# A change to a kernel

A Trainium2 kernel in Tile. Each change is traced through the code before it is run; then its result is given, and at the end why.

## The inputs

From the reference program:

~~~python
D_MODEL = 2048
BATCH = 1
SEQ = 512
DEPTH = 2
HEAD_DIM = 128
GRID_W = 64
NA_HEADS = 6
NA_WIN_H = 8
NA_WIN_W = 16
DN_HEADS = 6
DN_CONV = 5
DN_CHUNK = 64
MEM_HEADS = 4
MEM_LEN = 256
DIFF_HEADS = 6
DIFF_VDIM = 2 * HEAD_DIM
Q_BLOCK = 128
ROPE_THETA = 10000.0
EPS = 1e-6
N_EVEN = (DEPTH + 1) // 2
N_ODD = DEPTH // 2
NA_W = NA_HEADS * HEAD_DIM
DN_W = DN_HEADS * HEAD_DIM
MEM_W = MEM_HEADS * HEAD_DIM
DIFF_W = DIFF_HEADS * DIFF_VDIM
MIX_W = NA_W + DN_W + MEM_W
EVEN_IN = 4 * NA_W + 4 * DN_W + 4 * DN_HEADS + 2 * MEM_W
ODD_IN = 4 * DIFF_W + 2 * MEM_W
kernel_name = 'hybrid_grid_encoder_block'
_drawn_inputs = setup_inputs
def setup_inputs(seed: int = 0) -> dict:
    key = jax.random.key(seed)
    keys = iter(jax.random.split(key, 40))
    def nrm(shape, scale):
        return jax.random.normal(next(keys), shape, jnp.float32) * scale
    def gain(shape):
        return 1.0 + nrm(shape, 0.05)
    D = D_MODEL
    return {
        'x': nrm((BATCH, SEQ, D), 1.0),
        'mem': nrm((BATCH, MEM_LEN, D), 1.0),
        'mem_norm_g': gain((D,)),
        'e_ln_g': gain((N_EVEN, D)),
        'e_w_in': nrm((N_EVEN, D, EVEN_IN), D ** -0.5),
        'e_w_mem_kv': nrm((N_EVEN, D, 2 * MEM_W), D ** -0.5),
        'e_w_out': nrm((N_EVEN, MIX_W, D), MIX_W ** -0.5),
        'na_q_norm': gain((N_EVEN, HEAD_DIM)),
        'na_k_norm': gain((N_EVEN, HEAD_DIM)),
        'na_rpb': nrm((N_EVEN, NA_HEADS, 2 * NA_WIN_H - 1, 2 * NA_WIN_W - 1), 0.1),
        'dn_conv_w': nrm((N_EVEN, DN_CONV, 3 * DN_W), DN_CONV ** -0.5),
        'dn_a_log': jnp.log(jax.random.uniform(next(keys), (N_EVEN, 2, DN_HEADS), jnp.float32, 1.0, 16.0)),
        'dn_dt_bias': nrm((N_EVEN, 2, DN_HEADS), 0.1),
        'dn_out_norm': gain((N_EVEN, HEAD_DIM)),
        'e_mem_q_norm': gain((N_EVEN, HEAD_DIM)),
        'e_mem_k_norm': gain((N_EVEN, HEAD_DIM)),
        'o_ln_g': gain((N_ODD, D)),
        'o_w_in': nrm((N_ODD, D, ODD_IN), D ** -0.5),
        'o_w_mem_kv': nrm((N_ODD, D, 2 * MEM_W), D ** -0.5),
        'o_w_out': nrm((N_ODD, MIX_W, D), MIX_W ** -0.5),
        'df_q_norm': gain((N_ODD, HEAD_DIM)),
        'df_k_norm': gain((N_ODD, HEAD_DIM)),
        'df_lambda': nrm((N_ODD, 4, HEAD_DIM), 0.1),
        'df_subln': gain((N_ODD, DIFF_VDIM)),
        'o_mem_q_norm': gain((N_ODD, HEAD_DIM)),
        'o_mem_k_norm': gain((N_ODD, HEAD_DIM)),
    }
def setup_inputs(seed=0):
    import zlib
    import numpy as np
    out = dict(_drawn_inputs(seed))
    spreads = {}
    factors = {'mem_norm_g': 8.0,
     'na_q_norm': 8.0,
     'na_k_norm': 8.0,
     'na_rpb': 8.0,
     'dn_dt_bias': 8.0,
     'dn_out_norm': 2.832,
     'e_mem_q_norm': 8.0,
     'e_mem_k_norm': 8.0,
     'df_q_norm': 3.924,
     'df_k_norm': 3.598,
     'df_subln': 12.436,
     'o_mem_q_norm': 8.0,
     'o_mem_k_norm': 8.0}
    for name, (base, spread) in spreads.items():
        noise = np.random.default_rng([zlib.crc32(name.encode()), seed]).standard_normal(out[name].shape)
        drawn = base * np.exp(spread * noise) if base else spread * noise
        out[name] = __import__('jax').numpy.asarray(drawn.astype(out[name].dtype))
    for name, factor in factors.items():
        out[name] = (out[name] * factor).astype(out[name].dtype)
    return out
~~~

## The kernel

This version passes the check below. Parts that the changes do not touch are left out, as marked.

~~~python
import math
from contextlib import ExitStack
import concourse.bass as bass
import concourse.tile as tile
from concourse import mybir
from concourse._compat import with_exitstack
F32 = mybir.dt.float32
F32R = mybir.dt.float32r
AF = mybir.ActivationFunctionType
ALU = mybir.AluOpType
AX = mybir.AxisListType
P = 128
D = 2048
KT = D // P
T = 512
TT = T // P
M = 256
HD = 128
EPS = 1e-6
SCALE = HD ** -0.5
GW = 64
ROWS = T // GW
LAM_INIT = 0.8 - 0.6 * math.exp(-0.3 * 1)
NEG = -1.0e30
BIG = 3.0e38
RPBX = 47
VEC = {}
# ... lines 28 to 33 left out
NVEC = _o
CST = {}
_o = 0
for _n, _w in (("ident", 128), ("ones", 128), ("tri_f", 128), ("tri_b", 128),
               ("mx_f", 128), ("mx_b", 128), ("mn_f", 128), ("mn_b", 128), ("colmask", 256)):
    CST[_n] = (_o, _w)
    _o += _w
NCST = _o
LEVELS = (16, 32)
def _r(a, n):
    return list(range(a, a + n))
NA_COLS = [_r(h * 128, 128) + _r(768 + h * 128, 128) + _r(1536 + h * 128, 128) + (_r(6144, 24) if h == 0 else [])
           for h in range(6)]
DN_COLS = [[_r(3072 + i * 768 + h * 128, 128) for i in range(3)] for h in range(6)]
E_GATE = [_r(6680 + h * 128, 128) for h in range(4)] + [_r(2304 + h * 128, 128) for h in range(6)] + \
         [_r(5376 + h * 128, 128) for h in range(6)]
E_GATE_MIX = [12, 13, 14, 15] + list(range(12))
O_QK = [_r(h * 256, 256) + _r(1536 + h * 256, 256) for h in range(6)]
O_V = [_r(3072 + p * 512, 512) for p in range(3)]
O_GATE = [_r(6656 + h * 128, 128) for h in range(4)] + [_r(4608 + h * 128, 128) for h in range(12)]
O_GATE_MIX = [12, 13, 14, 15] + list(range(12))
def _kpu(n):
    return 8 if n == 128 else 4 if n == 256 else 2
# ... lines 57 to 73 left out
class WStream:
    def __init__(self, nc, pool, aps, copy, vec):
        self.nc, self.pool, self.aps, self.copy, self.vec = nc, pool, aps, copy, vec
        self.items = plan()
        self.at = 0
# ... lines 79 to 88 left out
        self.between, self.after = [], []
    def pieces(self, unit, w):
        n = 2 if unit < 1 else 1
        return [slice(i * w // n, (i + 1) * w // n) for i in range(n)]
    def load(self, upto):
        while self.loaded < min(upto, len(self.todo)):
            src, o, w = self.todo[self.loaded]
            raw = self.pool.tile([P, w], F32, tag="wr", bufs=RAW_BUFS, name="wr")
            dram = self.aps[src][o:o + P * w].rearrange("(p f) -> p f", p=P)
            for c in self.pieces(self.loaded, w):
                self.nc.sync.dma_start(raw[:, c], dram[:, c])
                if self.loaded < 1 and self.between:
                    self.between.pop(0)()
            self.raw[self.loaded] = raw
            self.loaded += 1
    def make(self, upto):
        while self.made < min(upto, len(self.todo)):
# ... lines 106 to 108 left out
            hi = self.pool.tile([P, w], F32R, tag="wh", bufs=SPLIT_BUFS, name="wh")
            lo = self.pool.tile([P, w], F32R, tag="wl", bufs=SPLIT_BUFS, name="wl")
            for c in self.pieces(self.made, w):
                self.copy(hi[:, c], raw[:, c])
                if self.after and c.start == 0:
                    self.after.pop(0)()
                self.vec.tensor_tensor(lo[:, c], raw[:, c], hi[:, c].bitcast(F32), op=ALU.subtract)
            self.ready[self.made] = (hi, lo)
            self.made += 1
    def width(self):
        return len(self.items[self.at][1])
    def ks(self):
        n = len(self.items[self.at][1])
        self.at += 1
        kpu = _kpu(n)
        for k0 in range(0, KT, kpu):
            u = self.unit
            self.unit += 1
            self.make(u + SPLIT_BUFS)
            self.load(u + SPLIT_BUFS + RAW_BUFS)
            hi, lo = self.ready.pop(u)
            for i in range(kpu):
                yield k0 + i, hi[:, i * n:(i + 1) * n], lo[:, i * n:(i + 1) * n]
ORDER = {"eo": E_GATE_MIX, "oo": O_GATE_MIX}
NW2 = 34
RAW_BUFS = 3
SPLIT_BUFS = 3
MANUAL = {mybir.EngineType.PE}
class Clock:
    def __init__(self):
        self.t = {"pe": 0.0, "vec": 0.0, "act": 0.0, "pool": 0.0}
        self.ready = {}
        self.due = 0.0
    def on(self, e, ns, outs, ins):
        t = self.t[e]
        for a in ins:
            t = max(t, self.ready.get(a.tensor.name, 0.0))
        t += ns
        if e != "dma":
            self.t[e] = t
        t += HOP
        for a in outs:
            self.ready[a.tensor.name] = t
        self.due = max(self.due, t)
    def dma(self, o, i, ns=7000.0):
        self.t["dma"] = 0.0
        self.on("dma", ns, [o], [i])
class Timed:
    def __init__(self, eng, clock, name, base, per):
        self.eng, self.clock, self.name, self.base, self.per = eng, clock, name, base, per
    def __getattr__(self, op):
        f = getattr(self.eng, op)
        def call(*a, **k):
            n = 1
            for d in (a[1] if op == "tensor_reduce" else a[0]).shape[1:]:
                n *= d
            ns = self.base + self.per * n
            if k.get("op") == ALU.pow:
                ns = 230.0 + 165.0 * n
            outs = [a[0]] + ([k["accum_out"]] if "accum_out" in k else []) + (
                [a[7]] if op == "tensor_tensor_reduce" else [])
            ins = [x for x in list(a[1:]) + list(k.values()) if hasattr(x, "tensor")]
            self.clock.on(self.name, ns, outs, ins)
            return f(*a, **k)
        return call
class Lanes:
    def __init__(self, n, clock):
        self.q = [[] for _ in range(n)]
        self.clock = clock
    def add(self, lane, *gens):
        self.q[lane].append([[g, self.clock.due] for g in gens])
    def step(self):
        c = self.clock
        for q in self.q:
            if q:
                for e in list(q[0]):
                    if e[1] + LAG > c.t["pe"]:
                        continue
                    c.due = 0.0
                    if next(e[0], None) is None:
                        q[0].remove(e)
                    e[1] = c.due
                if not q[0]:
                    q.pop(0)
    def force(self):
        self.clock.t["pe"] += 500.0
        self.step()
    def idle(self):
        return not any(self.q)
SLOT = 350
GS = 1
LAG = 200.0
HOP = 120.0
@with_exitstack
def tile_hybrid(ctx: ExitStack, tc: tile.TileContext, xT, memT, we, wo, wek, wok, weo, woo, vecs, rows, rpb,
                cst, lvl, rope, out):
    nc = tc.nc
    clock = Clock()
    vec = Timed(nc.vector, clock, "vec", 75.0, 1.05)
    pool_e = Timed(nc.gpsimd, clock, "pool", 150.0, 2.2)
    act = Timed(nc.scalar, clock, "act", 180.0, 0.83).activation
    def mm(o, lhsT, rhs, start, stop):
        n = 1
        for d in rhs.shape[1:]:
            n *= d
        clock.on("pe", max(n / 2.4, 106.0) if rhs.dtype == F32R else max(4 * n / 2.4, 100.0), [o], [lhsT, rhs])
        nc.tensor.matmul(o, lhsT, rhs, start=start, stop=stop)
    const = ctx.enter_context(tc.tile_pool(name="const", bufs=1))
    wpool = ctx.enter_context(tc.tile_pool(name="wpool", bufs=3))
    hl = ctx.enter_context(tc.tile_pool(name="hl", bufs=17))
    wk = ctx.enter_context(tc.tile_pool(name="wk", bufs=NW2))
    sm = ctx.enter_context(tc.tile_pool(name="sm", bufs=12))
    dram = ctx.enter_context(tc.tile_pool(name="dram", bufs=1, space=bass.MemoryType.DRAM))
    psA = ctx.enter_context(tc.tile_pool(name="psA", bufs=8, space=bass.MemoryType.PSUM))
# ... lines 223 to 225 left out
    def w2(dt=F32):
        return wk.tile([P, 512], dt, tag="w2", name="w2")
    def hl2():
        return hl.tile([P, 512], F32R, tag="hi", name="hi"), hl.tile([P, 512], F32R, tag="lo", name="lo")
    def small(n, name="s"):
        return sm.tile([P, 24], F32, tag="s", name=name, bufs=40)[:, 0:n]
    def tile_s(name):
        return wk.tile([P, P], F32, tag="s", name=name, bufs=10)
    def pb():
        return psA.tile([P, 512], F32, tag="pa", name="pa")
    def v3(ap, t):
        return ap.rearrange("p (t d) -> p t d", t=t)
    def bc(ap, n):
        return ap.unsqueeze(2).to_broadcast([ap.shape[0], ap.shape[1], n])
    vt = const.tile([P, NVEC], F32, name="vt")
    nc.scalar.dma_start(vt, vecs)
    ct = const.tile([P, NCST], F32, name="ct")
    def V(n, i=0, w=1):
        o, _ = VEC[n]
        return vt[:, o + i:o + i + w]
    def C(n):
        o, w = CST[n]
        return ct[:, o:o + w]
    ident, ones = C("ident"), C("ones")
    mhalf = const.tile([P, 24], F32, name="mhalf")
    nc.gpsimd.memset(mhalf, -0.5)
    early = const.tile([P, 1], F32, name="early")
    act(early, mhalf[:, 0:1], AF.Copy)
    warm = w2()
    nc.vector.memset(warm, 0.0)
    wps = pb()
    for i in range(3):
        nc.tensor.matmul(wps, warm[:, 0:P], warm, start=True, stop=True)
    def rsqrt(o, i):
        n = 1
        for s in i.shape[1:]:
            n *= s
        e = mhalf[:, 0:n]
        if len(i.shape) == 3:
            e = e.rearrange("p (a b) -> p a b", a=i.shape[1])
        pool_e.tensor_tensor(o, i, e, op=ALU.pow)
    def transpose(o, i, idn=None):
        clock.on("pe", 109.0, [o], [i])
        nc.tensor.transpose(o, i, ident if idn is None else idn)
    def copy(o, i, scale=1.0):
        act(o, i, AF.Copy, bias=0.0, scale=scale)
    def dma(o, i):
        clock.dma(o, i)
        nc.scalar.dma_start(o, i)
    W = WStream(nc, wpool, {"e": we, "o": wo, "ek": wek, "ok": wok, "eo": weo, "oo": woo}, copy, vec)
    def split(hi, lo, src, g):
        copy(hi, src, g)
        vec.scalar_tensor_tensor(lo, src, g, hi.bitcast(F32), op0=ALU.mult, op1=ALU.subtract)
    def split1(hi, lo, src):
        copy(hi, src)
        vec.tensor_tensor(lo, src, hi.bitcast(F32), op=ALU.subtract)
    def split_ps(ps, n):
        hi, lo = w2(F32R), w2(F32R)
        split1(hi[:, 0:n], lo[:, 0:n], ps[:, 0:n])
        return hi, lo
    def token_rstd(acc, n, name):
        ps = pb()
        for t in range(n):
            mm(ps[:, t:t + 1], acc[:, t * P:(t + 1) * P], ones[:, 0:1], start=True, stop=True)
        rstd = const.tile([P, n], F32, name=name)
        r2d = const.tile([P, n], F32, name=name + "2")
        ms = small(n)
        vec.tensor_scalar(ms, ps[:, 0:n], 1.0 / D, EPS, op0=ALU.mult, op1=ALU.add)
        rsqrt(rstd, ms)
        vec.scalar_tensor_tensor(r2d, rstd, 1.0 / HD, rstd, op0=ALU.mult, op1=ALU.mult)
        return rstd, r2d
    def bcast_cols(cols):
        ps = pb()
        for t in range(TT):
            mm(ps[:, t * P:(t + 1) * P], cols[t].to_broadcast([P, P]), ident, start=True, stop=True)
        return ps
    def rstd_rows(rstd):
        ps = bcast_cols([rstd[:, t:t + 1] for t in range(TT)])
        full = const.tile([P, 512], F32, name="rB")
        half = const.tile([P, 512], F32, name="rhB")
        vec.tensor_copy(full, ps)
        copy(half, full, 0.5)
        return full, half
    def sumsq_add(acc, src, first, w=512):
        if first:
            act(acc, src, AF.Square)
            return
        sq = w2()[:, 0:w]
        act(sq, src, AF.Square)
        vec.tensor_tensor(acc, acc, sq, op=ALU.add)
    def run(gen):
        while True:
            try:
                next(gen)
            except StopIteration as e:
                clock.due = 0.0
                return e.value
            lanes.step()
    def chunk(hi, lo, nt, hook=None):
# ... lines 325 to 328 left out
        done = 0
        for k, wh, wl in W.ks():
            if hook is not None and k + 2 < KT:
                hook(k + 2)
# ... lines 333 to 342 left out
    def group(hi, lo, order=range(KT), hook=None):
        ps = pb()
        for i, wh, wl in W.ks():
            k = order[i]
            if hook is not None:
                hook(i)
            mm(ps, wh, hi[k], start=(i == 0), stop=False)
            mm(ps, wh, lo[k], start=False, stop=False)
            mm(ps, wl, hi[k], start=False, stop=(i == KT - 1))
            if i % GS == GS - 1 and i < KT - 1:
                yield
        return ps
    def evac(i, o, src):
        if i % 2:
            vec.tensor_copy(o, src)
        else:
            copy(o, src)
    def head_scale(raws, nh, r2d, rstd):
        nt = len(raws)
        sv = small(nt * nh).rearrange("p (t h) -> p t h", t=nt)
        for t in range(nt):
            sq = w2()[:, 0:nh * HD]
            act(sq, raws[t][:, 0:nh * HD], AF.Square)
            vec.tensor_reduce(sv[:, t, :], sq.rearrange("p (h d) -> p h d", h=nh), AX.X, ALU.add)
        s1 = small(nt * nh).rearrange("p (t h) -> p t h", t=nt)
        vec.tensor_tensor(s1, sv, bc(r2d, nh), op=ALU.mult)
        vec.tensor_scalar(s1, s1, EPS, None, op0=ALU.add)
        s2 = small(nt * nh).rearrange("p (t h) -> p t h", t=nt)
        rsqrt(s2, s1)
        s3 = small(nt * nh).rearrange("p (t h) -> p t h", t=nt)
        vec.tensor_tensor(s3, s2, bc(rstd, nh), op=ALU.mult)
        return s3
    def scale_heads(raw, s, nh):
        r = raw[:, 0:nh * HD].rearrange("p (h d) -> p h d", h=nh)
        vec.tensor_tensor(r, r, bc(s, HD), op=ALU.mult)
    def transposed(parts, g):
        ps = pb()
        n = len(parts) * P
        for i, a in enumerate(parts):
            transpose(ps[:, i * P:(i + 1) * P], a)
        hi, lo = w2(F32R), w2(F32R)
        split(hi[:, 0:n], lo[:, 0:n], ps[:, 0:n], g)
        return hi, lo
    def mm3(o, lh, ll, rh, rl, start=True, stop=True):
        mm(o, lh, rh, start=start, stop=False)
        mm(o, lh, rl, start=False, stop=False)
        mm(o, ll, rh, start=False, stop=stop)
# ... lines 390 to 392 left out
    def fetch_x():
        raw = w2()
        nc.sync.dma_start(raw, xT[:, len(xraw), :])
        xraw.append(raw)
    late = []
    summed = []
    def sum_x():
        sumsq_add(acc0[0], late.pop(0), not summed)
        summed.append(1)
    def load_x(k):
        raw = xraw[k]
        hi, lo = hl2()
        split(hi, lo, raw, V("e_ln", k))
        if k == 0:
            acc0.append(const.tile([P, 512], F32, tag="acc", name="acc"))
        late.append(raw)
        if k >= 9:
            sum_x()
        xh.append(hi)
        xl.append(lo)
    mhi, mlo = [], []
    macc = const.tile([P, M], F32, name="macc")
    mraw = []
    def fetch_mem():
        raw = w2()
        nc.sync.dma_start(raw, memT[:, 2 * len(mraw):2 * len(mraw) + 2, :])
        mraw.append(raw)
    def load_mem(j):
        raw = mraw[j]
        hi, lo = w2(F32R), w2(F32R)
        for i in range(2):
            s = slice(i * M, (i + 1) * M)
            split(hi[:, s], lo[:, s], raw[:, s], V("mem_ln", 2 * j + i))
            sumsq_add(macc, raw[:, s], j == 0 and i == 0, M)
            mhi.append(hi[:, s])
            mlo.append(lo[:, s])
    mem_spill = dram.tile([P, 4, 512], F32, name="mem_spill")
    mstat = []
    def mem_kv(layer):
        gk = V("emk" if layer == 0 else "omk")
        def hi_(k, t):
            return mhi[k][:, t * P:(t + 1) * P]
        def lo_(k, t):
            return mlo[k][:, t * P:(t + 1) * P]
# ... lines 437 to 470 left out
        for t in range(2):
# ... lines 472 to 475 left out
            else:
                r = w2()
                copy(r, banks[t], mrstd[:, t:t + 1])
                nc.scalar.dma_start(mem_spill[:, 2 + t, :], r)
        return kts, vs
    mem_kv1 = []
    def reload_mem():
        raws = []
        for i in range(4):
            r = w2()
            dma(r, mem_spill[:, i, :])
            raws.append(r)
        yield 1
        for r in raws:
            hi, lo = w2(F32R), w2(F32R)
            split1(hi, lo, r)
            mem_kv1.append((hi, lo))
            yield 1
    def mem_attention(xh, xl, rs, gq, kv, keep, hook=None):
# ... lines 495 to 505 left out
        def head(h):
            qh, ql = transposed([raws[t][:, h * P:(h + 1) * P] for t in range(TT)], gq)
            yield 1
            kh, kl = kts[h // 2]
            ks = slice((h % 2) * M, (h % 2 + 1) * M)
            pss = [pb(), pb()]
            for t in range(TT):
                qs = slice(t * P, (t + 1) * P)
                mm3(pss[t // 2][:, (t % 2) * M:(t % 2 + 1) * M], qh[:, qs], ql[:, qs], kh[:, ks], kl[:, ks])
            nm, l, rl = small(4), small(4), small(4)
            for pr in range(2):
                mx = small(2)
                vec.tensor_reduce(mx, v3(pss[pr], 2), AX.X, ALU.max)
                vec.tensor_scalar(nm[:, 2 * pr:2 * pr + 2], mx, -SCALE, None, op0=ALU.mult)
            ps_ = [w2(), w2()]
            for t in range(TT):
                c = slice((t % 2) * M, (t % 2 + 1) * M)
                act(ps_[t // 2][:, c], pss[t // 2][:, c], AF.Exp, bias=nm[:, t:t + 1], scale=SCALE,
                    accum_out=l[:, t:t + 1])
            vec.reciprocal(rl, l)
            for t in range(TT):
                c = slice((t % 2) * M, (t % 2 + 1) * M)
                vec.tensor_scalar(ps_[t // 2][:, c], ps_[t // 2][:, c], rl[:, t:t + 1], None, op0=ALU.mult)
            yield 1
# ... lines 530 to 538 left out
            po = pb()
            hs = slice(h * P, (h + 1) * P)
            for pr in range(2):
                ph, pl = pts[pr]
# ... lines 543 to 546 left out
            f = w2()
            copy(f, po)
            yield 1
            keep(12 + h, f)
        for h in range(4):
            lanes.add(1, head(h))
    def gates(xh, xl, rows, order, mix, parked=()):
        for i in order:
# ... lines 555 to 560 left out
            th = w2()
            act(th, z, AF.Tanh)
            vec.scalar_tensor_tensor(z, th, 1.0, z, op0=ALU.add, op1=ALU.mult)
            lanes.step()
# ... lines 565 to 570 left out
    def out_proj(mix, order, consume):
        mh, ml = [None] * KT, [None] * KT
        def make(i):
            k = order[i]
            mh[k], ml[k] = hl2()
            split1(mh[k], ml[k], mix[k])
        for j in range(KT):
            consume(j, run(group(mh, ml, order, make if j == 0 else None)))
    mix = [None] * KT
    st0 = []
    mix_d = dram.tile([P, KT, T], F32, name="mix_d")
    parked = {}
    def keep(i, f):
        if i in (5, 10, 11):
            mix[i] = f
        else:
            nc.sync.dma_start(mix_d[:, i, :], f)
            parked[i] = mix_d[:, i, :]
    def rs0():
        while late:
            sum_x()
        st0.extend(token_rstd(acc0[0], TT, "rstd0"))
        return st0
    def xs(k, t):
        return xh[k][:, t * P:(t + 1) * P]
    def xsl(k, t):
        return xl[k][:, t * P:(t + 1) * P]
    ba_d = dram.tile([T, 24], F32, name="ba_d")
    def na_head(h, hook=None):
# ... lines 600 to 603 left out
        if h == 0:
            for t in range(TT):
                b = small(24)
                copy(b, banks[t][:, 384:408], rstd[:, t:t + 1])
                dma(ba_d[t * P:(t + 1) * P, :], b)
        two = [w2(), w2()]
# ... lines 610 to 615 left out
    def na_task(h, raws, vh, vl, xb):
# ... lines 617 to 625 left out
        vec.scalar_tensor_tensor(tb[:, 0:256], xb[:, 0:256], 1.0 / SCALE, C("colmask"), op0=ALU.mult, op1=ALU.add)
        copy(tb[0:64, 256:512], xb[0:64, 256:512], 1.0 / SCALE)
        yield 1
        pss = [pb(), pb()]
        ps_ = [w2(), w2()]
        blocks = []
        for i in range(3):
            qs = slice(64 + 128 * i, 192 + 128 * i)
            ks = slice(128 * i, 128 * i + 256)
            blocks.append((i // 2, slice((i % 2) * M, (i % 2 + 1) * M), P, qs, ks, slice(0, 256)))
        for j in range(2):
            qs = slice(448 * (1 - j), 448 * (1 - j) + 64)
            ks = slice(384 * (1 - j), 384 * (1 - j) + 128)
            blocks.append((1, slice(256 + j * P, 256 + (j + 1) * P), 64, qs, ks, slice(256 + j * P, 384 + j * P)))
        for b, c, n, qs, ks, bs in blocks:
            mm3(pss[b][0:n, c], qh[:, qs], ql[:, qs], kh[:, ks], kl[:, ks])
        nm, l, rl = small(5), small(5), small(5)
        nc.gpsimd.memset(l, 1.0)
        for i, (b, c, n, qs, ks, bs) in enumerate(blocks):
            vec.tensor_tensor_reduce(ps_[b][0:n, c], pss[b][0:n, c], tb[0:n, bs], -SCALE, BIG, ALU.add, ALU.min,
                                     nm[0:n, i:i + 1])
        for i, (b, c, n, qs, ks, bs) in enumerate(blocks):
            a = ps_[b][0:n, c]
            act(a, a, AF.Exp, bias=nm[0:n, i:i + 1], scale=-1.0, accum_out=l[0:n, i:i + 1])
        vec.reciprocal(rl, l)
        for i, (b, c, n, qs, ks, bs) in enumerate(blocks):
            a = ps_[b][0:n, c]
            vec.tensor_scalar(a, a, rl[0:n, i:i + 1], None, op0=ALU.mult)
# ... lines 654 to 665 left out
        po = pb()
        first = True
        for vv, a_, b_ in ((vh, ah, bh), (vh, al_, bl), (vl, ah, bh)):
            v0, v1, v2, v3_ = (vv[:, i * P:(i + 1) * P] for i in range(4))
            last = vv is vl
            mm(po[:, 0:192], v0, a_[:, 0:192], start=first, stop=False)
            mm(po[:, 192:448], v2, b_[:, 0:256], start=False, stop=False)
            mm(po[:, 64:320], v1, a_[:, 192:448], start=False, stop=False)
            if first:
                mm(po[:, 320:448], v3_, b_[:, 256:384], start=False, stop=False)
                mm(po[:, 448:512], v3_, b_[:, 384:448], start=False, stop=False)
            else:
                mm(po[:, 320:512], v3_, b_[:, 256:448], start=False, stop=last)
            first = False
        f = w2()
        copy(f, po)
        yield 1
        keep(h, f)
    NH = 12
    ba = const.tile([P, TT, 24], F32, name="ba")
    def g3(name):
        return const.tile([P, TT, NH], F32, name=name)
    G, sG, nekb, ekd, ege, bet = g3("G"), g3("sG"), g3("nekb"), g3("ekd"), g3("ege"), g3("bet")
    def load_ba():
        bd = ba_d.rearrange("(c r) f -> r c f", r=8)
        for t in range(TT):
            for j in range(2):
                dma(ba[j * 64:(j + 1) * 64, t, :], bd[2 * t + j])
    g_d = dram.tile([NH * T], F32, name="g_d")
    def delta_gates():
        load_ba()
        yield 1
        def t24(name):
            return const.tile([P, TT, 24], F32, name=name)
        yb, ab, uu, du, ru = t24("yb"), t24("ab"), t24("uu"), t24("du"), t24("ru")
        vec.tensor_copy(yb[:, :, 0:12], ba[:, :, 0:12])
        vec.tensor_tensor(yb[:, :, 12:24], ba[:, :, 12:24], V("dtb", 0, 12).unsqueeze(1).to_broadcast([P, TT, 12]),
                          op=ALU.add)
        vec.scalar_tensor_tensor(ab, yb, -1.0, yb, op0=ALU.mult, op1=ALU.max)
        act(ab, ab, AF.Exp, scale=-1.0)
        vec.tensor_scalar(uu, ab, 1.0, None, op0=ALU.add)
        vec.tensor_scalar(du, uu, -1.0, None, op0=ALU.add)
        vec.tensor_tensor(du, ab, du, op=ALU.subtract)
        vec.reciprocal(ru, uu)
        vec.tensor_tensor(du, du, ru, op=ALU.mult)
        act(uu, uu, AF.Ln)
        vec.tensor_tensor(uu, uu, du, op=ALU.add)
        lnb, gg = g3("lnb"), g3("gg")
        vec.scalar_tensor_tensor(lnb, yb[:, :, 0:12], 0.0, uu[:, :, 0:12], op0=ALU.min, op1=ALU.subtract)
        vec.scalar_tensor_tensor(gg, yb[:, :, 12:24], 0.0, uu[:, :, 12:24], op0=ALU.max, op1=ALU.add)
        ea = const.tile([P, 12], F32, name="ea")
        act(ea, V("al", 0, 12), AF.Exp)
        vec.tensor_scalar(ea, ea, -1.0, None, op0=ALU.mult)
        vec.tensor_tensor(gg, gg, ea.unsqueeze(1).to_broadcast([P, TT, NH]), op=ALU.mult)
        yield 1
        gps = pb()
        gf = gg.rearrange("p t h -> p (t h)")
        mm(gps[:, 0:48], C("tri_f"), gf, start=True, stop=True)
        mm(gps[:, 48:96], C("tri_b"), gf, start=True, stop=True)
        mm(gps[:, 96:144], ones, gf, start=True, stop=True)
        gv = gps[:, 0:144].rearrange("p (k t h) -> p k t h", k=3, t=TT)
        vec.tensor_copy(G[:, :, 0:6], gv[:, 0, :, 0:6])
        vec.tensor_copy(G[:, :, 6:12], gv[:, 1, :, 6:12])
        vec.tensor_tensor(sG, G, lnb, op=ALU.add)
        vec.tensor_tensor(ekd, gv[:, 2], G, op=ALU.subtract)
        act(ege, gv[:, 2], AF.Exp)
        act(ekd, ekd, AF.Exp)
        act(nekb, sG, AF.Exp)
        vec.tensor_scalar(nekb, nekb, -1.0, None, op0=ALU.mult)
        act(bet, lnb, AF.Exp)
        gt = tile_s("gt")[:, 0:48]
        pool_e.tensor_copy(gt.rearrange("p (h t) -> p t h", t=TT), G)
        yield 1
        gps = pb()
        transpose(gps[0:48, 0:P], gt)
        gr = tile_s("gr")
        copy(gr[0:48, :], gps[0:48, 0:P])
        yield 1
        dma(g_d.rearrange("(h c) -> h c", c=P), gr[0:48, :])
        yield 1
    cw = const.tile([P, 90], F32, name="cw")
    vec.tensor_scalar(cw, V("conv", 0, 90), 0.5, None, op0=ALU.mult)
    pads = [const.tile([P, 516], F32, tag=f"pad{i}", name=f"pad{i}") for i in range(3)]
    for pdt in pads:
        nc.gpsimd.memset(pdt[:, 0:2], 0.0)
        nc.gpsimd.memset(pdt[:, 514:516], 0.0)
    def dn_conv(b, i):
        h = b.h
        ps = run(group(xh, xl))
        pd = pads[i]
        vec.tensor_tensor(pd[:, 2:514].rearrange("p (r c) -> p c r", r=8), ps.rearrange("p (c r) -> p c r", r=8),
                          rows0[0].rearrange("p (c r) -> p c r", r=8), op=ALU.mult)
        lanes.add(3, dn_taps(b, i))
    def dn_taps(b, i):
# ... lines 760 to 766 left out
        th = w2()
        act(th, c, AF.Tanh)
        yield 1
        vec.scalar_tensor_tensor(c, th, 1.0, c, op0=ALU.add, op1=ALU.mult)
        yield 1
        b.qkv.append(c)
    def mm4(lh, rh):
        ps = pb()
        for c in range(TT):
            s = slice(c * P, (c + 1) * P)
            mm(ps[:, s], lh[:, s], rh[:, s], start=True, stop=True)
        return ps
    def tr4(src):
        ps = pb()
        for c in range(TT):
            s = slice(c * P, (c + 1) * P)
            transpose(ps[:, s], src[:, s])
        return ps
    def cm(m):
        return m.unsqueeze(1).to_broadcast([P, TT, P])
    class Box:
        pass
    CS = 129 * P
    a_d = [dram.tile([2 * TT * CS], F32, name=f"a_d{i}") for i in range(2)]
    x_d = [dram.tile([2 * TT * CS], F32, name=f"x_d{i}") for i in range(2)]
    def rows_ap(t, d):
        return bass.AP(tensor=t.tensor, offset=t.offset + d * TT * CS, ap=[[P, P], [CS, TT], [1, P]])
    def blocks_ap(t):
        return bass.AP(tensor=t.tensor, offset=t.offset, ap=[[16 * 129, 64], [P, 16], [1, 16]])
    def zero_scratch():
        z = w2()
        nc.gpsimd.memset(z, 0.0)
        for x in x_d:
            for d in range(2):
                nc.sync.dma_start(rows_ap(x, d), v3(z, 4))
    eye16 = const.tile([64, 256], F32, name="eye16")
    def make_eye():
        nc.gpsimd.memset(eye16, 0.0)
        nc.gpsimd.memset(eye16[:, 0:256:17], 1.0)
    def dn_head(h):
        b = Box()
        b.h, b.oacc, b.started, b.left, b.n = h, None, False, 2, [None, None]
        b.a, b.qk, b.qd, b.inv = [], [], [], None
        b.qkv = []
        for i in range(3):
            dn_conv(b, i)
        lanes.add(2, dn_prep(b))
        lanes.add(4, *[dn_levels(b, d) for d in range(2)])
        lanes.add(0, *[dn_rec(b, d, d * 6 + h) for d in range(2)])
    def dn_prep(b):
        while len(b.qkv) < 3:
            yield 1
        rows_ = []
        for d in range(2):
            r = w2()
            dma(r, bass.AP(tensor=g_d.tensor, offset=g_d.offset + (d * 6 + b.h) * T, ap=[[0, P], [1, T]]))
            rows_.append(r)
        b.q, b.k, b.v = b.qkv
        sq = w2()
        act(sq, b.q, AF.Square)
        kps = tr4(b.k)
        sk = w2()
        act(sk, kps, AF.Square)
        ks = small(4)
        vec.tensor_reduce(ks, v3(sk, 4), AX.X, ALU.add)
        vec.tensor_scalar(ks, ks, EPS, None, op0=ALU.add)
        rk = small(4)
        rsqrt(rk, ks)
        b.kt = w2()
        vec.tensor_tensor(v3(b.kt, 4), v3(kps, 4), bc(rk, P), op=ALU.mult)
        yield 1
        vps = tr4(b.v)
        b.vt = w2()
        copy(b.vt, vps)
        qs = pb()
        for t in range(TT):
            mm(qs[:, t:t + 1], sq[:, t * P:(t + 1) * P], ones[:, 0:1], start=True, stop=True)
        rq = small(4)
        vec.tensor_scalar(rq, qs[:, 0:4], EPS, None, op0=ALU.add)
        b.rq = small(4)
        rsqrt(b.rq, rq)
        vec.tensor_scalar(b.rq, b.rq, SCALE, None, op0=ALU.mult)
        kps = tr4(b.kt)
        b.kT = w2()
        copy(b.kT, kps)
        yield 1
        kkp = mm4(b.kT, b.kT)
        kk = w2()
        copy(kk, kkp)
        kqp = mm4(b.kT, b.q)
        kq = w2()
        copy(kq, kqp)
        yield 1
        ad, xd = a_d[b.h % 2], x_d[b.h % 2]
        At = [None, None]
        for d in range(2):
            hd, n = d * 6 + b.h, "fb"[d]
            R = rows_[d]
            A = w2()
            for t in range(TT):
                s = slice(t * P, (t + 1) * P)
                vec.scalar_tensor_tensor(A[:, s], R[:, s], sG[:, t, hd:hd + 1], C("mx_" + n), op0=ALU.subtract,
                                         op1=ALU.max)
            act(A, A, AF.Exp, scale=-1.0)
            pool_e.tensor_tensor(A, A, kk, op=ALU.mult)
            b.a.append(A)
            qk = w2()
            for t in range(TT):
                s = slice(t * P, (t + 1) * P)
                vec.scalar_tensor_tensor(qk[:, s], R[:, s], G[:, t, hd:hd + 1], C("mn_" + n), op0=ALU.subtract,
                                         op1=ALU.min)
            act(qk, qk, AF.Exp)
            qd = w2()
            act(qd, R, AF.Exp)
            yield 1
            if d == 0:
                At[0] = A
            else:
                aps = tr4(A)
                At[1] = w2()
                copy(At[1], aps)
                yield 1
            dma(rows_ap(ad, d), v3(At[d], 4))
            pool_e.tensor_tensor(qk, qk, kq, op=ALU.mult)
            pool_e.tensor_tensor(qd, qd, b.q, op=ALU.mult)
            b.qk.append(qk)
            b.qd.append(qd)
        yield 1
        g, x = w2()[0:64, 0:256], w2()[0:64, 0:256]
        dma(g.rearrange("p (i j) -> p i j", i=16), blocks_ap(ad))
        pool_e.tensor_copy(x, eye16)
        x3 = x.rearrange("p (j c) -> p c j", c=16)
        yield 1
        for i in range(1, 16):
            tmp = w2()[0:64, 0:i * i].rearrange("p (c j) -> p c j", c=i)
            row = g[:, 16 * i:16 * i + i].unsqueeze(1).to_broadcast([64, i, i])
            vec.tensor_tensor(tmp, row, x3[:, 0:i, 0:i], op=ALU.mult)
            vec.tensor_reduce(x[:, 16 * i:16 * i + i], tmp, AX.X, ALU.add, negate=True)
        xt = w2()[0:32, 0:256]
        copy(xt.rearrange("p (j i) -> p i j", i=16), x[0:32, :].rearrange("p (i j) -> p i j", i=16))
        yield 1
        blocks = blocks_ap(xd)
        for rows_s, src in ((slice(0, 32), xt), (slice(32, 64), x[32:64, :])):
            dma(blocks[rows_s], src.rearrange("p (i j) -> p i j", i=16))
        yield 1
        inv = []
        for d in range(2):
            r = w2()
            dma(v3(r, 4), rows_ap(xd, d))
            inv.append(r)
        yield 1
        b.inv = inv
    def dn_levels(b, d):
        while len(b.a) <= d:
            yield 1
        A = b.a[d]
        def half(a, s, other):
            return a.rearrange("p (k two s) -> p k two s", two=2, s=s)[:, :, (1 - d) ^ other, :]
        def dense(a, s, o):
            copy(o.rearrange("p (k s) -> p k s", s=s), half(a, s, 1))
            return o
        Ad = []
        at = w2()
        Ad.append(dense(A, 16, at[:, 0:256]))
        yield 1
        Ad.append(dense(A, 32, at[:, 256:512]))
        Ad.append(dense(A, 64, w2()[:, 0:256]))
        while b.inv is None:
            yield 1
        N = b.inv[d]
        for li, s in enumerate((16, 32, 64)):
            Nd = dense(N, s, w2()[:, 0:256])
            pps = pb()
            for i in range(2):
                c = slice(i * P, (i + 1) * P)
                mm(pps[:, c], Ad[li][:, c], half(N[:, i * 2 * P:(i + 1) * 2 * P], s, 0), start=True, stop=True)
            yield 1
            mps = pb()
            for i in range(2):
                c = slice(i * P, (i + 1) * P)
                transpose(mps[:, c], Nd[:, c])
            Mm = w2()
            copy(Mm[:, 0:256], mps[:, 0:256])
            Pm = w2()
            vec.tensor_tensor(v3(Pm[:, 0:256], 2), v3(pps[:, 0:256], 2),
                              lv[:, li, :].unsqueeze(1).to_broadcast([P, 2, P]), op=ALU.mult)
            yield 1
            nps = pb()
            for i in range(2):
                c = slice(i * P, (i + 1) * P)
                mm(nps[:, c], Mm[:, c], Pm[:, c], start=True, stop=True)
            vec.tensor_tensor(half(N, s, 0), half(N, s, 0), nps[:, 0:256].rearrange("p (k s) -> p k s", s=s),
                              op=ALU.subtract)
            yield 1
        b.n[d] = N
    def dn_rec(b, d, hd):
        while b.n[d] is None:
            yield 1
        N, qk, qd = b.n[d], b.qk[d], b.qd[d]
        if b.oacc is None:
            b.oacc = pb()
        S = None
        order = list(range(TT) if d == 0 else range(TT - 1, -1, -1))
        for i, c in enumerate(order):
            s = slice(c * P, (c + 1) * P)
            r = tile_s("vb")
            copy(r, b.vt[:, s], bet[:, c, hd:hd + 1])
            yield 1
            if S is not None:
                kps = pb()
                mm(kps[:, 0:P], b.kT[:, s], S, start=True, stop=True)
                mm(b.oacc[:, s], qd[:, s], S, start=not b.started, stop=False)
                b.started = True
                vec.scalar_tensor_tensor(r, kps[:, 0:P], nekb[:, c, hd:hd + 1], r, op0=ALU.mult, op1=ALU.add)
                yield 1
            vps = pb()
            mm(vps[:, 0:P], N[:, s], r, start=True, stop=True)
            vn = tile_s("vn")
            if i < TT - 1:
                vd = tile_s("vd")
                copy(vd, vps[:, 0:P], ekd[:, c, hd:hd + 1])
            vec.tensor_copy(vn, vps[:, 0:P])
            yield 1
            if i < TT - 1:
                sps = pb()
                mm(sps[:, 0:P], b.kt[:, s], vd, start=True, stop=True)
                S2 = tile_s("S")
                if S is None:
                    copy(S2, sps[:, 0:P])
                else:
                    vec.scalar_tensor_tensor(S2, S, ege[:, c, hd:hd + 1], sps[:, 0:P], op0=ALU.mult, op1=ALU.add)
                S = S2
            mm(b.oacc[:, s], qk[:, s], vn, start=not b.started, stop=(b.left == 1 and i == TT - 1))
            b.started = True
        b.left -= 1
        if b.left == 0:
            lanes.add(0, dn_finish(b))
    def dn_finish(b):
        oacc = b.oacc
        sq = w2()
        act(sq, oacc, AF.Square)
        os_ = small(4)
        vec.tensor_reduce(os_, v3(sq, 4), AX.X, ALU.add)
        s2 = small(4)
        vec.tensor_tensor(s2, b.rq, b.rq, op=ALU.mult)
        vec.scalar_tensor_tensor(os_, os_, 1.0 / HD, s2, op0=ALU.mult, op1=ALU.mult)
        vec.tensor_scalar(os_, os_, EPS, None, op0=ALU.add)
        so = small(4)
        rsqrt(so, os_)
        vec.tensor_tensor(so, so, b.rq, op=ALU.mult)
        o = w2()
        vec.tensor_tensor(v3(o, 4), v3(oacc, 4), bc(so, P), op=ALU.mult)
        yield 1
        ops = tr4(o)
        f = w2()
        copy(f.rearrange("p (c r) -> p c r", r=8), ops.rearrange("p (r c) -> p c r", r=8), V("dn_on"))
        yield 1
        keep(6 + b.h, f)
    W.between = [fetch_x, fetch_x]
    for i in range(3):
        W.load(i + 1)
        if i > 0:
            fetch_x()
            fetch_x()
    nc.scalar.dma_start(ct, cst)
    while len(xraw) < KT:
        fetch_x()
    load_x(0)
    W.after = [lambda: load_x(1)]
    def kv0():
        for _ in range(8):
            fetch_mem()
        na_head(0, lambda k: load_mem(k - 2) if k < 10 else None)
        lanes.add(2, delta_gates())
        return mem_kv(0)
# ... lines 1042 to 1044 left out
    def bcast_task(rstd, out):
        out.extend(rstd_rows(rstd))
        yield 1
# ... lines 1048 to 1050 left out
    lv = const.tile([P, 3, P], mybir.dt.bfloat16, tag="lv", name="lv")
# ... lines 1052 to 1064 left out
    while not lanes.idle():
        lanes.force()
    lp = small(2)
    lam4 = V("lam", 0, 4).rearrange("p (a b) -> p a b", b=2)
    vec.tensor_tensor(lp, lam4[:, :, 0], lam4[:, :, 1], op=ALU.mult)
    lps = pb()
    mm(lps[:, 0:2], ones, lp, start=True, stop=True)
    le = small(2)
    act(le, lps[:, 0:2], AF.Exp)
    nlam = const.tile([P, 1], F32, name="nlam")
    vec.tensor_tensor(nlam, le[:, 1:2], le[:, 0:1], op=ALU.subtract)
    vec.tensor_scalar(nlam, nlam, -LAM_INIT, None, op0=ALU.add)
    sub = const.tile([P, 2], F32, name="sub")
# ... lines 1078 to 1082 left out
    for i in range(2):
        ta = const.tile([P, TT, HD], F32, tag=f"pad{i}", name=f"ta{i}")
        tb_ = const.tile([P, TT, HD], F32, tag=("pad2", "lv")[i], name=f"tb{i}")
        g1 = rw[:, i * 128:i * 128 + 64].unsqueeze(1).to_broadcast([P, TT, 64])
        g2 = rw[:, i * 128 + 64:i * 128 + 128].unsqueeze(1).to_broadcast([P, TT, 64])
        c3, s3 = v3(cs[:, 0:256], TT), v3(cs[:, 256:512], TT)
        vec.tensor_tensor(ta[:, :, 0:64], c3, g1, op=ALU.mult)
        vec.tensor_tensor(ta[:, :, 64:128], c3, g2, op=ALU.mult)
# ... lines 1091 to 1093 left out
    x1_d = dram.tile([P, KT, T], F32, name="x1_d")
    xh, xl = [], []
    acc1 = const.tile([P, 512], F32, tag="acc", name="acc1")
    def to_x1(j, ps):
        xr = w2()
        nc.sync.dma_start(xr, xT[:, j, :])
        f = w2()
        vec.tensor_tensor(f, ps, xr, op=ALU.add)
        nc.sync.dma_start(x1_d[:, j, :], f)
        sumsq_add(acc1, f, j == 0)
        hi, lo = hl2()
        split(hi, lo, f, V("o_ln", j))
        xh.append(hi)
        xl.append(lo)
# ... lines 1108 to 1111 left out
    def rs1():
        st1.extend(token_rstd(acc1, TT, "rstd1"))
        return st1
    def kv1():
        while len(mem_kv1) < 4:
            lanes.force()
        return mem_kv1[0:2], mem_kv1[2:4]
    mix1_d = dram.tile([P, KT, T], F32, name="mix1_d")
    parked1 = {}
    def keep1(i, f):
        if 8 <= i < 12:
            mix1[i] = f
        else:
            nc.sync.dma_start(mix1_d[:, i, :], f)
            parked1[i] = mix1_d[:, i, :]
# ... lines 1127 to 1130 left out
    def ys(k, t):
        return xh[k][:, t * P:(t + 1) * P]
    def ysl(k, t):
        return xl[k][:, t * P:(t + 1) * P]
# ... lines 1135 to 1154 left out
    def diff_head(h):
# ... lines 1156 to 1163 left out
        if h % 2 == 0:
            banks = run(chunk(ys, ysl, 4))
            pair.clear()
            for t in range(TT):
                vh, vl = w2(F32R), w2(F32R)
                split(vh, vl, banks[t], rstd1[:, t:t + 1])
                pair.append((vh, vl))
        c = slice((h % 2) * 256, (h % 2 + 1) * 256)
        lanes.add(1, diff_task(h, raws, [(vh[:, c], vl[:, c]) for vh, vl in pair], go))
    def diff_task(h, raws, vhs, go):
        while not go:
            yield 1
        qk = [None] * 4
        for i in (0, 2, 1, 3):
            qk[i] = split_ps(tr4_cols(raws, i), 512)
            if i in (2, 3):
                yield 1
        def scores(t):
            qs = slice(t * P, (t + 1) * P)
            nm, ls, rl = small(2), small(2), small(2)
            pss, pm = [], []
            for m in range(2):
# ... lines 1186 to 1203 left out
        def turn(p):
            return split_ps(tr4(p), 512)
# ... lines 1206 to 1237 left out
    def tr4_cols(raws, i):
        ps = pb()
        for t in range(TT):
            transpose(ps[:, t * P:(t + 1) * P], raws[t][:, i * P:(i + 1) * P])
        return ps
# ... lines 1243 to 1245 left out
    def to_out(j, ps):
        xr = w2()
        nc.sync.dma_start(xr, x1_d[:, j, :])
        o = w2()
        vec.tensor_tensor(o, ps, xr, op=ALU.add)
        nc.sync.dma_start(out[:, j, :], o)
    out_proj(mix1, O_GATE_MIX, to_out)
def _layout(inputs):
# ... lines 1254 to 1256 left out
    def fm(a):
        return np.ascontiguousarray(a.T.reshape(KT, P, a.shape[0]).transpose(1, 0, 2))
# ... lines 1259 to 1273 left out
    def put(n, a):
        o, w = VEC[n]
        vecs[:, o:o + w] = a
# ... lines 1277 to 1292 left out
    r, rk = np.arange(8)[:, None, None], np.arange(8)[None, None, :]
    def bias(first, rows_, cols):
        a_, b_ = np.arange(rows_)[:, None, None, None], np.arange(cols)[None, None, :, None]
        return rp[:, 7 - r[None] + rk[None], first - a_ + b_].reshape(6, rows_ * 8, cols * 8)
# ... lines 1297 to 1307 left out
    def put(n, a):
        o, w = CST[n]
        c[:, o:o + w] = a
# ... lines 1311 to 1332 left out
_INS = ["xT", "memT", "we", "wo", "wek", "wok", "weo", "woo", "vecs", "rows", "rpb", "cst", "lvl", "rope"]
def kernel(**inputs):
# ... lines 1335 to 1342 left out
    for name in _INS:
        a = laid[name]
        arrays[f"in_{name}_dram"] = a
        args.append(nc.dram_tensor(f"in_{name}_dram", a.shape, _mybir.dt.from_np(a.dtype), kind="ExternalInput").ap())
    args.append(nc.dram_tensor("out_0_dram", (P, KT, T), F32, kind="ExternalOutput").ap())
# ... lines 1348 to 1354 left out
~~~

## The check

Each version is built for the chip and then run in the instruction-level simulator with its race detector on. The run must end, and the outputs must be finite and agree with the reference within bounds. A version can fail by a data race, a semaphore race, a deadlock, NaN or inf, wrong values, a read of memory that it has not written, or a refusal by the build. The simulator fills memory that was never written with NaN and refuses most reads of bytes that still belong to an earlier tile. Tile gives a tile its slot at its first write; tiles of one tag take their slots in the order in which the code first writes them, while other ready work may be reordered; a deadlock over slots is found when the kernel is built.

## Change 1, to the kernel above

~~~diff
--- before.py
+++ after.py
@@ -179,7 +179,7 @@
         self.q[lane].append([[g, self.clock.due] for g in gens])
     def step(self):
         c = self.clock
-        for q in self.q:
+        for q in self.q[:1] + self.q[2:] + self.q[1:2]:
             if q:
                 for e in list(q[0]):
                     if e[1] + LAG > c.t["pe"]:
@@ -692,6 +692,7 @@
             for j in range(2):
                 dma(ba[j * 64:(j + 1) * 64, t, :], bd[2 * t + j])
     g_d = dram.tile([NH * T], F32, name="g_d")
+    nG = []
     def delta_gates():
         load_ba()
         yield 1
@@ -727,6 +728,11 @@
         vec.tensor_copy(G[:, :, 0:6], gv[:, 0, :, 0:6])
         vec.tensor_copy(G[:, :, 6:12], gv[:, 1, :, 6:12])
         vec.tensor_tensor(sG, G, lnb, op=ALU.add)
+        vec.tensor_scalar(gg, G, -1.0, None, op0=ALU.mult)
+        nG.append(gg)
+        for n_, op_ in (("mx_f", ALU.is_lt), ("mn_f", ALU.is_gt)):
+            o_ = CST[n_][0]
+            vec.tensor_scalar(ct[:, o_:o_ + 2 * P], ct[:, o_:o_ + 2 * P], 0.0, None, op0=op_)
         vec.tensor_tensor(ekd, gv[:, 2], G, op=ALU.subtract)
         act(ege, gv[:, 2], AF.Exp)
         act(ekd, ekd, AF.Exp)
@@ -822,13 +828,12 @@
             dma(r, bass.AP(tensor=g_d.tensor, offset=g_d.offset + (d * 6 + b.h) * T, ap=[[0, P], [1, T]]))
             rows_.append(r)
         b.q, b.k, b.v = b.qkv
-        sq = w2()
-        act(sq, b.q, AF.Square)
         kps = tr4(b.k)
         sk = w2()
-        act(sk, kps, AF.Square)
         ks = small(4)
-        vec.tensor_reduce(ks, v3(sk, 4), AX.X, ALU.add)
+        for t in range(TT):
+            c = slice(t * P, (t + 1) * P)
+            act(sk[:, c], kps[:, c], AF.Square, accum_out=ks[:, t:t + 1])
         vec.tensor_scalar(ks, ks, EPS, None, op0=ALU.add)
         rk = small(4)
         rsqrt(rk, ks)
@@ -838,11 +843,12 @@
         vps = tr4(b.v)
         b.vt = w2()
         copy(b.vt, vps)
-        qs = pb()
+        qps = tr4(b.q)
+        rq = small(4)
         for t in range(TT):
-            mm(qs[:, t:t + 1], sq[:, t * P:(t + 1) * P], ones[:, 0:1], start=True, stop=True)
-        rq = small(4)
-        vec.tensor_scalar(rq, qs[:, 0:4], EPS, None, op0=ALU.add)
+            c = slice(t * P, (t + 1) * P)
+            act(sk[:, c], qps[:, c], AF.Square, accum_out=rq[:, t:t + 1])
+        vec.tensor_scalar(rq, rq, EPS, None, op0=ALU.add)
         b.rq = small(4)
         rsqrt(b.rq, rq)
         vec.tensor_scalar(b.rq, b.rq, SCALE, None, op0=ALU.mult)
@@ -850,32 +856,30 @@
         b.kT = w2()
         copy(b.kT, kps)
         yield 1
-        kkp = mm4(b.kT, b.kT)
-        kk = w2()
-        copy(kk, kkp)
-        kqp = mm4(b.kT, b.q)
-        kq = w2()
-        copy(kq, kqp)
-        yield 1
+        kk, kq = [], []
+        for rhs, out, m in ((b.kT, kk, "mx_"), (b.q, kq, "mn_")):
+            ps = mm4(b.kT, rhs)
+            for d in range(2):
+                r = w2()
+                vec.tensor_tensor(v3(r, 4), v3(ps, 4), cm(C(m + "fb"[d])), op=ALU.mult)
+                out.append(r)
+            yield 1
         ad, xd = a_d[b.h % 2], x_d[b.h % 2]
         At = [None, None]
         for d in range(2):
-            hd, n = d * 6 + b.h, "fb"[d]
+            hd = d * 6 + b.h
             R = rows_[d]
-            A = w2()
+            A, qk = w2(), w2()
             for t in range(TT):
                 s = slice(t * P, (t + 1) * P)
-                vec.scalar_tensor_tensor(A[:, s], R[:, s], sG[:, t, hd:hd + 1], C("mx_" + n), op0=ALU.subtract,
-                                         op1=ALU.max)
-            act(A, A, AF.Exp, scale=-1.0)
-            pool_e.tensor_tensor(A, A, kk, op=ALU.mult)
+                act(A[:, s], R[:, s], AF.Exp, bias=sG[:, t, hd:hd + 1], scale=-1.0)
+            vec.scalar_tensor_tensor(A, A, BIG, kk[d], op0=ALU.min, op1=ALU.mult)
             b.a.append(A)
-            qk = w2()
+            yield 1
             for t in range(TT):
                 s = slice(t * P, (t + 1) * P)
-                vec.scalar_tensor_tensor(qk[:, s], R[:, s], G[:, t, hd:hd + 1], C("mn_" + n), op0=ALU.subtract,
-                                         op1=ALU.min)
-            act(qk, qk, AF.Exp)
+                act(qk[:, s], R[:, s], AF.Exp, bias=nG[0][:, t, hd:hd + 1])
+            vec.scalar_tensor_tensor(qk, qk, BIG, kq[d], op0=ALU.min, op1=ALU.mult)
             qd = w2()
             act(qd, R, AF.Exp)
             yield 1
@@ -887,7 +891,6 @@
                 copy(At[1], aps)
                 yield 1
             dma(rows_ap(ad, d), v3(At[d], 4))
-            pool_e.tensor_tensor(qk, qk, kq, op=ALU.mult)
             pool_e.tensor_tensor(qd, qd, b.q, op=ALU.mult)
             b.qk.append(qk)
             b.qd.append(qd)
@@ -934,14 +937,14 @@
         while b.inv is None:
             yield 1
         N = b.inv[d]
+        Nd = dense(N, 16, w2()[:, 0:256])
         for li, s in enumerate((16, 32, 64)):
-            Nd = dense(N, s, w2()[:, 0:256])
+            yield 1
             pps = pb()
             for i in range(2):
                 c = slice(i * P, (i + 1) * P)
                 mm(pps[:, c], Ad[li][:, c], half(N[:, i * 2 * P:(i + 1) * 2 * P], s, 0), start=True, stop=True)
-            yield 1
-            mps = pb()
+            mps = pps[:, 256:512]
             for i in range(2):
                 c = slice(i * P, (i + 1) * P)
                 transpose(mps[:, c], Nd[:, c])
@@ -957,7 +960,9 @@
                 mm(nps[:, c], Mm[:, c], Pm[:, c], start=True, stop=True)
             vec.tensor_tensor(half(N, s, 0), half(N, s, 0), nps[:, 0:256].rearrange("p (k s) -> p k s", s=s),
                               op=ALU.subtract)
-            yield 1
+            if li < 2:
+                Nd = dense(N, 2 * s, w2()[:, 0:256])
+        yield 1
         b.n[d] = N
     def dn_rec(b, d, hd):
         while b.n[d] is None:
~~~

### Trace

1. The hunks, in order.
- `Lanes.step`: lane 1 is stepped last; issue order only.
- `nG = []`: a new list.
- `delta_gates`: `gg` becomes -G and goes into `nG`; `ct` columns of mx_f/mx_b and mn_f/mn_b are rewritten in place with `is_lt`/`is_gt` against 0.
- `dn_prep` k norm: four Square ACTIVATEs from `kps` with `accum_out=ks[:, t]` replace the reduce; `sq` is removed.
- q norm: `qps = tr4(b.q)` (tag pa), Square into `sk`, `accum_out=rq[:, t]`.
- kk, kq: two masked w2 tiles each, written by VectorE from PSUM.
- A, qk: Exp per 128-column slice with a pointer bias, then `min BIG` and multiply.
- The GpSimd multiply `qk*kq` is removed.
- `dn_levels`: `mps` becomes `pps[:, 256:512]`; `Nd` and the yields move.

2. Mask rewrite, offsets. CST gives mx_f 512, mx_b 640, mn_f 768, mn_b 896. The slices are 512:768 and 768:1024, so `colmask` at 1024 is untouched. `ct` is written by `nc.scalar.dma_start(ct, cst)`, printed before the driver reaches `kv0`. The only printed readers of mx_/mn_ are in `dn_prep`, queued on lane 2 behind `delta_gates`, which runs once. A lane advances only `q[0]`, so the rewrite and `nG.append` precede every read of `nG[0]`.

3. Mask meaning. The values are set in `_constants`, which is left out. The old code computed `exp(-max(R - sG, mx))` and `exp(min(R - G, mn))`. On a kept entry, with j = column and i = partition: the decay exponent there is at most 0. So R - sG is at least 0 for A, and R - G is at most 0 for qk. A kept entry of mx could hold either 0 or a large negative value, and both make the old code correct. The new `is_lt 0` gives 1 only for the negative form, and `is_gt 0` only for a positive mn. With zeros the masks would be all 0 and values would go wrong. The printed `NEG` and `BIG` do not settle it; this point stays open.

4. `gg` overwritten. The three matmuls on `gf` read `gg` earlier in trace order, and Tile tracks that write-after-read. `gg` is [P,4,12] like `G`, and `nG[0][:, t, hd:hd+1]` is a [P,1] fp32 SBUF pointer, a legal ScalarE bias.

5. Norms. `kps` holds tokens on partitions, so the accumulator over 128 columns gives the sum of squares per token, as the reduce did. Each of columns 0..3 of `ks` and `rq` is written by one ACTIVATE before `tensor_scalar` reads it. `tr4(b.q)` puts tokens on partitions likewise, which matches the old ones-matmul layout [token, t]. `sk` is scratch only.

6. Arithmetic of the new exponent. Can the Exp overflow now that the clamp has moved behind it? G is the cumulative sum over 128 partitions (`tri_f`, `tri_b`) of `gg = -exp(a_log) * softplus(a + dt_bias)`. `exp(a_log)` is drawn from 1 to 16. `dt_bias` has spread 0.1 × 8 = 0.8 and the projection has roughly unit spread, so softplus averages about 0.8 to 0.9. A middle head with rate 8 loses about 7 per token, which puts G near -900 at the end of a chunk. Even rate 1 gives about -100.

`R` is row `hd` of `g_d` broadcast over partitions, so `R[i, j] = G_j`. The line `act(A[:, s], R[:, s], AF.Exp, bias=sG[:, t, hd:hd + 1], scale=-1.0)` evaluates exp(G_i + lnb_i - G_j) for all 128×128 pairs, unmasked.
- t=0, d=0, partition 0, column 127, rate 8: the exponent is about -7 + 900 - 0.7, near 890.
- t=1, 2, 3: the same, since G restarts per chunk.
- d=1: the cumulative sum runs backwards and the opposite triangle overflows.

fp32 exp overflows above about 88.7, reached about 13 tokens off the diagonal at rate 8. The tile `A` therefore receives +inf over much of one triangle. `act(qk[:, s], R[:, s], AF.Exp, bias=nG[0]...)` gives exp(G_j - G_i), which overflows in the other triangle. The old lines applied `op1=ALU.max` and `op1=ALU.min` before the Exp, which kept these entries out of range of overflow.

7. What follows the inf. `scalar_tensor_tensor(A, A, BIG, kk[d], min, mult)` computes min(inf, 3e38) = 3e38 and multiplies by `kk[d]`. On the overflowing triangle that is finite × 0 = 0, provided the mask is 0 there. The product is 0 and not NaN, so the outputs could come out finite and right. The inf still stands in SBUF, written by ScalarE and read by VectorE, in the first `dn_prep` with any substantial rate. The check counts NaN or inf on the way as a failure. Whether the simulator stops on an intermediate inf, the Trainium skill does not say.

8. Bank sharing in `dn_levels`. The matmuls write `pps` columns 0:128 and 128:256 with `start=True`. The transposes write 256:384 and 384:512. The Trainium skill's "PSUM — Partial Sum Buffer" says `first_mm` clears bits over the bank and leaves data; nothing accumulates here, so all four blocks survive. ScalarE reads 256:512 and VectorE reads 0:256 of the same bank, which that page names a collision if concurrent. Both are accesses to one tile, and Tile serialises same-bank pairs of two engines within a tensor, which orders them.

9. `Nd` order. li=0 takes `dense(N, 16)` before any update, as before. For li=1 and 2, `dense(N, 2*s)` is traced after the subtract of the previous level, which matches the old position at the top of the next trip. The last trip takes no new `Nd`, and `b.n[d] = N` follows.

10. Slots. Tag w2 has 34 slots. At the peak `dn_prep` now holds four masked tiles in place of two, `sk` lives across one yield, `sq` is gone, and `qk` is first written one yield later than `A`. Tag pa has 8 banks: `qps` replaces `qs`, the yield between `pps` and its readers is gone, and `mps` takes no bank, so PSUM pressure falls. The w2 peak across lanes depends on the left-out driver and the Clock, so a total cannot be formed. A build-time slot deadlock is possible but not shown by the printed lines.

11. Removed GpSimd multiplies. Their dependencies pass to the VectorE instructions, which read `kk[d]` and `kq[d]` after those are written on the same tiles.

12. Weighing. A slot deadlock (step 10) would be met first, at build, but is only possible. The mask convention (step 3) rests on unseen constants. The overflow of step 6 follows from the input ranges on every schedule and is met in the first DeltaNet head's Exp. A pass would need the run to tolerate that inf until `min BIG` clamps it. The forecast is a failure by inf from `act(A[:, s], ...)`.

Verdict before the run: it produces NaN or inf (chance of passing: 30 in 100).

### Result

The version produced NaN or inf.

~~~text
NonfiniteError: dt.float32@w2_2434_set:[[512, 128], [1, 128]]_acted has 6302 nonfinite elements, 38.46435546875%
~~~

## Trying a fix

Step 6 found it. `w2_2434` is one 128-column slice of a 512-column w2 tile written by an ACTIVATE; 6302 of its 16384 elements are nonfinite, fewer than a triangle's 8128. Whether it belongs to `A` or `qk` is not stated. Both need bounding before Exp.

~~~diff
--- before.py
+++ after.py
@@ -873,5 +873,6 @@
             for t in range(TT):
                 s = slice(t * P, (t + 1) * P)
-                act(A[:, s], R[:, s], AF.Exp, bias=sG[:, t, hd:hd + 1], scale=-1.0)
+                vec.tensor_scalar(A[:, s], R[:, s], sG[:, t, hd:hd + 1], -80.0, op0=ALU.subtract, op1=ALU.max)
+            act(A, A, AF.Exp, scale=-1.0)
             vec.scalar_tensor_tensor(A, A, BIG, kk[d], op0=ALU.min, op1=ALU.mult)
             b.a.append(A)
@@ -879,5 +880,6 @@
             for t in range(TT):
                 s = slice(t * P, (t + 1) * P)
-                act(qk[:, s], R[:, s], AF.Exp, bias=nG[0][:, t, hd:hd + 1])
+                vec.tensor_scalar(qk[:, s], R[:, s], nG[0][:, t, hd:hd + 1], 80.0, op0=ALU.add, op1=ALU.min)
+            act(qk, qk, AF.Exp)
             vec.scalar_tensor_tensor(qk, qk, BIG, kq[d], op0=ALU.min, op1=ALU.mult)
             qd = w2()
~~~

Both Exp inputs are now bounded so that the result is at most exp(80), about 5.5e34, and the masks in `kk` and `kq` turn the discarded entries into 0. Kept exponents are at most about 0 and are unchanged. No tile is added. The risks are the mask signs in left-out constants, and an issue order altered through `Clock`, which could bring a w2 slot deadlock. The mask signs are likely right, since the old clamps needed opposite extremes. Chance of passing: 82 in 100.

The patched version passed the check.

The pass confirms that bounding both Exp inputs removes the overflow, and that the rewritten masks keep the needed entries; it was not run on a chip. This cures the fault. It gives up the subtraction folded into ScalarE's `bias` and leaves the two `min BIG` redundant. The forecast's "the old clamps needed opposite extremes" does not settle the signs of the kept entries: as step 3 says of mx, a kept 0 would also have served.

## Why change 1 failed

The message supplies the deciding rule: an ACTIVATE's result is checked for nonfinite elements, so the later `min BIG` is never reached. Before the change, `op1=ALU.max` and `op1=ALU.min` bounded the masked exponents before the Exp.

By fp32 arithmetic, `min(inf, BIG)` times a masked zero is 0 (not run on a chip), so harm there is unsettled.

The trace in hindsight. Step 6 decided it, and its overflow arithmetic holds. The result settles step 7's doubt: the simulator stops on the intermediate value at the ACTIVATE itself. Step 10's doubt is settled too: both the failing and the patched version got past the build, so neither has a slot deadlock. Step 3's doubt is settled by the patched version, which keeps the `is_lt`/`is_gt` rewrite and passes: kept entries are negative in mx and positive in mn, not 0. Step 6's decay sizes were estimates from the input ranges.

To carry over. When a change moves a mask or clamp from before an Exp to after it, compute the exponent on the masked entries from the input ranges. A value past about 88.7 stops this check at the ACTIVATE, whatever a later `min` would do.
